# A change to a kernel

A Trainium2 kernel in Tile for eight cores. Each change is traced through the code before it is run; then its result is given, and at the end why.

## The inputs

From the reference program:

~~~python
D_MODEL = 1024
BATCH = 1
SEQ = 256
DEPTH = 2
D_FF = 2816
CHUNK = 128
A_GROUPS = 8
A_GROUP_DIM = 128
A_WIDTH = A_GROUPS * A_GROUP_DIM
B_HEAD_DIM = 64
B_WIDTH = D_MODEL
B_HEADS = B_WIDTH // B_HEAD_DIM
DECAY_LORA = 64
AAA_LORA = 64
MV_LORA = 32
GATE_WIDTH = 2 * D_MODEL
SHIFT_WIDTH_FIRST = 3 * B_WIDTH + DECAY_LORA + AAA_LORA
SHIFT_WIDTH_REST = SHIFT_WIDTH_FIRST + MV_LORA
IN_WIDTH_FIRST = GATE_WIDTH + 2 * A_WIDTH + SHIFT_WIDTH_FIRST
IN_WIDTH_REST = GATE_WIDTH + 2 * A_WIDTH + SHIFT_WIDTH_REST
NORM_EPS = 1e-6
LN_EPS = 1e-5
GN_EPS = 64e-5
kernel_name = "hybrid_gmlp_rwkv7_macaron"
_first_inputs = setup_float32
_narrow_inputs = setup_float32
~~~

The reference program's inputs, by name, type and shape, before any split over the cores:

~~~text
x: bfloat16 [1, 256, 1024]
w_in_first: bfloat16 [1024, 7296]
mu_first: bfloat16 [3200]
w_in_rest: bfloat16 [1, 1024, 7328]
mu_rest: bfloat16 [1, 3232]
rwkv_v0: bfloat16 [1, 1024]
rwkv_v2: bfloat16 [1, 32, 1024]
ffn1_norm: bfloat16 [2, 1024]
ffn1_w_gu: bfloat16 [2, 1024, 5632]
ffn1_w_down: bfloat16 [2, 2816, 1024]
mix_norm: bfloat16 [2, 1024]
sgu_ln_g: bfloat16 [2, 1024]
sgu_ln_b: bfloat16 [2, 1024]
sgu_w_s: bfloat16 [2, 8, 128, 128]
sgu_b_s: bfloat16 [2, 8, 128]
rwkv_w0: bfloat16 [2, 1024]
rwkv_w2: bfloat16 [2, 64, 1024]
rwkv_a0: bfloat16 [2, 1024]
rwkv_a2: bfloat16 [2, 64, 1024]
rwkv_k_k: bfloat16 [2, 1024]
rwkv_k_a: bfloat16 [2, 1024]
rwkv_r_k: bfloat16 [2, 16, 64]
rwkv_gn_g: bfloat16 [2, 1024]
rwkv_gn_b: bfloat16 [2, 1024]
w_proj_a: bfloat16 [2, 1024, 1024]
w_proj_b: bfloat16 [2, 1024, 1024]
w_out: bfloat16 [2, 1024, 1024]
ffn2_norm: bfloat16 [2, 1024]
ffn2_w_gu: bfloat16 [2, 1024, 5632]
ffn2_w_down: bfloat16 [2, 2816, 1024]
final_norm: bfloat16 [1024]
~~~

## The kernel

This version passes the check below.

~~~python
import math
from concourse import mybir
import concourse.bass as bass
BF = mybir.dt.bfloat16
F32 = mybir.dt.float32
ACT = mybir.ActivationFunctionType
ALU = mybir.AluOpType
AX = mybir.AxisListType
GROUPS = [list(range(8))]
ALL = ("core_a", "core_b", "hbm")
P = 128
EPS = 1e-6
C0 = math.sqrt(2.0 / math.pi)
CD = -0.5 * math.exp(-0.5)
def input_shard_spec():
    last = (None, ALL)
    return {
        "rwkv_v0": last,
        "rwkv_v2": (None, None, ALL),
        "ffn1_w_down": (None, ALL, None),
        "ffn2_w_down": (None, ALL, None),
        "sgu_ln_g": last,
        "sgu_ln_b": last,
        "sgu_w_s": (None, ALL, None, None),
        "sgu_b_s": (None, ALL, None),
        "rwkv_w0": last,
        "rwkv_w2": (None, None, ALL),
        "rwkv_a0": last,
        "rwkv_a2": (None, None, ALL),
        "rwkv_k_k": last,
        "rwkv_k_a": last,
        "rwkv_r_k": (None, ALL, None),
        "rwkv_gn_g": last,
        "rwkv_gn_b": last,
        "w_proj_a": (None, None, ALL),
        "w_proj_b": (None, None, ALL),
        "w_out": (None, ALL, None),
    }
V_W0, V_A0, V_V0, V_KK, V_KA = 0, 2, 4, 6, 8
V_GNG, V_GNB, V_LNG, V_LNB, V_RK = 10, 12, 14, 16, 18
V_MU = (20, 24)
V_MV = 28
NV = 29
V_NM, V_N2, V_N1 = 0, 2, 4
OFFS = {"r": 4096, "k": 5120, "v": 6144, "va": 3072, "u": 2048, "ga": 0, "gb": 1024}
def kernel(tc, ins, outs):
    from contextlib import ExitStack
    with ExitStack() as es:
        _body(es, tc, ins, outs)
def _body(es, tc, ins, outs):
    nc = tc.nc
    out = outs[0]
    pid = nc.sync.partition_id()
    pool = lambda name, bufs=1, **k: es.enter_context(tc.tile_pool(name=name, bufs=bufs, **k))
    cst = pool("cst")
    wts = pool("wts")
    rcv = pool("rcv")
    wkp = [pool("wka"), pool("wkb")]
    psp = [pool("psa", 4, space=bass.MemoryType.PSUM), pool("psb", 4, space=bass.MemoryType.PSUM)]
    def bank(h, shape, dt=F32):
        return psp[h].tile(shape, dt, name="bank")
    def sb(h, shape, dt, name, bufs=1):
        return wkp[h].tile(shape, dt, name=name, bufs=bufs)
    mm = nc.tensor.matmul
    act = nc.scalar.activation
    V = nc.vector
    sync = nc.sync
    adma = nc.scalar.dma_start
    sdma = sync.dma_start
    g = nc.gpsimd
    identf = cst.tile([P, P], F32, name="identf")
    V.memset(identf[:], 1.0)
    sel = lambda o, i, op, base, pat, cm, fill=0.0: g.affine_select(
        out=o, in_=i, compare_op=op, fill=fill, base=base, pattern=pat, channel_multiplier=cm)
    sel(identf[:], identf[:], ALU.is_equal, 0, [[-1, P]], 1)
    ident = cst.tile([P, P], BF, name="ident")
    V.tensor_copy(ident[:], identf[:])
    rowg = cst.tile([8, P], BF, name="rowg")
    adma(out=rowg[:], in_=ins["ffn1_norm"][0].rearrange("(k p) -> k p", k=8))
    xin = [cst.tile([P, 1024], BF, name=f"xin{h}") for h in range(2)]
    sdma(out=xin[0][:], in_=ins["x"][0, 0:P, :])
    adma(out=xin[1][:], in_=ins["x"][0, P:2 * P, :])
    W = {}
    ffw = []
    for i in range(3):
        t = {}
        for key in "gu":
            t[key] = wts.tile([P, 8, 384], BF, name=f"ff{key}{i}")
            V.memset(t[key][:, :, 352:384], 0.0)
        t["d"] = wts.tile([P, 3, 1024], BF, name=f"ffd{i}")
        ffw.append(t)
    chain = []
    def wdma(out, in_, throttle):
        i = sdma(out=out, in_=in_)
        if throttle and len(chain) >= 2:
            tc.add_manual_dep(i.ins, chain[-2].ins.name,
                              mybir.DependencyInfo(mybir.DependencyClass.Sync, mybir.DependencyReason.DATA))
        chain.append(i)
    def load_ffn(l, f, thr, slot):
        gu, dn = ins[f"{f}_w_gu"], ins[f"{f}_w_down"]
        t = ffw[slot]
        for key, base in (("g", 0), ("u", 2816)):
            src = gu[l, :, bass.ds(pid * 352 + base, 352)].rearrange("(k p) m -> p k m", p=P)
            n = 2 if thr else 4
            for q in range(0, 8, n):
                wdma(t[key][:, q:q + n, 0:352], src[:, q:q + n, :], thr)
        if thr:
            for q in range(2):
                wdma(t["d"][:, q, :], dn[l, q * P:(q + 1) * P, :], thr)
        else:
            wdma(t["d"][:, 0:2, :], dn[l, 0:2 * P, :].rearrange("(q p) m -> p q m", p=P), thr)
        wdma(t["d"][0:96, 2, :], dn[l, 256:352, :], thr)
        W[f, l] = t
    def load_in(l, thr, keys):
        src = ins["w_in_first"][:, :] if l == 0 else ins["w_in_rest"][0, :, :]
        nl = 128 if l == 0 else 160
        if ("in", l) not in W:
            pos = {"r": 0, "k": 128, "v": 256, "l": 384, "ga": 384 + nl, "gb": 512 + nl, "u": 640 + nl, "va": 768 + nl}
            W["in", l] = (wts.tile([P, 8, 896 + nl], BF, name="win"), pos)
        w, pos = W["in", l]
        for key in keys:
            if key == "l":
                wdma(w[:, :, 384:384 + nl], src[:, 7168:7168 + nl].rearrange("(k p) m -> p k m", p=P), thr)
            else:
                wdma(w[:, :, pos[key]:pos[key] + 128],
                     src[:, bass.ds(pid * 128 + OFFS[key], 128)].rearrange("(k p) m -> p k m", p=P), thr)
    def load_po(l, thr):
        pa = wts.tile([P, 2, 8, P], BF, name="wp")
        wdma(pa[:, 0], ins["w_proj_a"][l].rearrange("(k p) m -> p k m", p=P), thr)
        wdma(pa[:, 1], ins["w_proj_b"][l].rearrange("(k p) m -> p k m", p=P), thr)
        wo = wts.tile([P, 1024], BF, name="wo")
        wdma(wo[:], ins["w_out"][l], thr)
        W["p", l] = pa
        W["o", l] = wo
    load_ffn(0, "ffn1", False, 0)
    xsl = cst.tile([P, 2, P], BF, name="xsl")
    sdma(out=xsl[:], in_=ins["x"][0, :, bass.ds(pid * P, P)].rearrange("(h p) f -> p h f", p=P))
    rows = cst.tile([NV, P], BF, name="rows")
    V.memset(rows[:], 0.0)
    rowsn = cst.tile([6, P], BF, name="rowsn")
    for nm, r in (("mix_norm", V_NM), ("ffn2_norm", V_N2), ("ffn1_norm", V_N1)):
        sdma(out=rowsn[r:r + 2, :], in_=ins[nm][:, bass.ds(pid * P, P)])
    gfb = cst.tile([P, P], BF, name="gfb")
    load_in(0, True, ("l", "k", "r", "v"))
    for l in range(2):
        mu = ins["mu_first"][0:3200] if l == 0 else ins["mu_rest"][0, 0:3200]
        sdma(out=rows[V_MU[l]:V_MU[l] + 3, :],
             in_=mu[0:3072].rearrange("(j f) -> j f", j=3)[:, bass.ds(pid * P, P)])
    load_in(0, True, ("va", "u", "ga", "gb"))
    load_po(0, True)
    sdma(out=gfb[:], in_=ins["final_norm"][bass.ds(pid * P, P)].partition_broadcast(P))
    load_ffn(0, "ffn2", True, 1)
    load_ffn(1, "ffn1", True, 2)
    load_in(1, True, ("l", "k", "r", "v", "va", "u", "ga", "gb"))
    load_po(1, True)
    ones = cst.tile([P, P], BF, name="ones")
    V.memset(ones[:], 1.0)
    onesf = cst.tile([P, P], F32, name="onesf")
    V.memset(onesf[:], 1.0)
    m1 = cst.tile([P, 2, P], BF, name="m1")
    m2 = cst.tile([P, 3, P], BF, name="m2")
    V.memset(m1[:], -1.0)
    V.memset(m2[:], 1.0)
    V.memset(m2[:, 1, :], -1.0)
    sel(m1[:, 0, :], m1[:, 0, :], ALU.is_gt, 0, [[1, P]], -1)
    sel(m1[:, 1, :], m1[:, 1, :], ALU.is_gt, 0, [[-1, P]], 1)
    sel(m2[:, 0, :], m2[:, 0, :], ALU.is_gt, 0, [[1, P]], -1)
    sel(m2[:, 1, :], m2[:, 1, :], ALU.is_ge, 0, [[1, P]], -1)
    sel(m2[:, 2, :], m2[:, 2, :], ALU.is_ge, 0, [[1, P]], -1)
    low = cst.tile([P, P], BF, name="low")
    V.memset(low[:], 1.0)
    sel(low[:], low[:], ALU.is_ge, 0, [[-1, P]], 1)
    bd1 = cst.tile([P, P], BF, name="bd1")
    V.memset(bd1[:], 0.0)
    V.memset(bd1[0:64, 0:64], 1.0)
    V.memset(bd1[64:128, 64:128], 1.0)
    hsel = cst.tile([P, 2], BF, name="hsel")
    V.memset(hsel[:], 0.0)
    V.memset(hsel[0:64, 0:1], 1.0)
    V.memset(hsel[64:128, 1:2], 1.0)
    mhalf = cst.tile([P, 2], F32, name="mhalf")
    V.memset(mhalf[:], -0.5)
    ceps = cst.tile([P, 1], F32, name="ceps")
    V.memset(ceps[:], EPS / 8)
    def rsqrt(o, i, n=1):
        g.tensor_tensor(o, i, mhalf[:, 0:n], ALU.pow)
    wsl = cst.tile([P, 2, P], BF, name="wsl")
    bsbc = cst.tile([P, 2, P], BF, name="bsbc")
    w2p = [cst.tile([P, P], BF, name=f"w2p{l}") for l in range(2)]
    a2p = [cst.tile([P, P], BF, name=f"a2p{l}") for l in range(2)]
    v2 = cst.tile([32, P], BF, name="v2")
    for t in w2p + a2p:
        V.memset(t[:], 0.0)
    gdma = g.dma_start
    def load_small():
        for nm, r in (("rwkv_w0", V_W0), ("rwkv_a0", V_A0), ("rwkv_k_k", V_KK), ("rwkv_k_a", V_KA),
                      ("rwkv_gn_g", V_GNG), ("rwkv_gn_b", V_GNB)):
            gdma(out=rows[r:r + 2, :], in_=ins[nm][:, :])
        for nm, r in (("sgu_ln_g", V_LNG), ("sgu_ln_b", V_LNB)):
            gdma(out=rows[r:r + 2, :], in_=ins[nm][:, :])
        gdma(out=rows[V_RK:V_RK + 2, :], in_=ins["rwkv_r_k"].rearrange("l h d -> l (h d)"))
        gdma(out=rows[V_V0:V_V0 + 1, :], in_=ins["rwkv_v0"][:, :])
        for l in range(2):
            mu = ins["mu_first"][0:3200] if l == 0 else ins["mu_rest"][0, 0:3200]
            gdma(out=rows[V_MU[l] + 3:V_MU[l] + 4, :], in_=mu[3072:3200].rearrange("(o f) -> o f", o=1))
        gdma(out=rows[V_MV:V_MV + 1, 0:32], in_=ins["mu_rest"][0:1, 3200:3232])
        for l in range(2):
            gdma(out=w2p[l][0:64, :], in_=ins["rwkv_w2"][l])
            gdma(out=a2p[l][64:128, :], in_=ins["rwkv_a2"][l])
        gdma(out=wsl[:], in_=ins["sgu_w_s"].rearrange("l g t s -> t (l g) s"))
        gdma(out=bsbc[:], in_=ins["sgu_b_s"].rearrange("l g t -> (l g t)").partition_broadcast(P).rearrange("p (l t) -> p l t", l=2))
        gdma(out=v2[:], in_=ins["rwkv_v2"][0])
    col = lambda t, i: t[:, i:i + 1]
    T = {}
    def prep_norms():
        pt = bank(1, [P, 6], BF)
        nc.tensor.transpose(pt[:], rowsn[:], ident[:6, :6])
        nv = cst.tile([P, 6], F32, name="nv")
        V.tensor_copy(nv[:], pt[:])
        nh = cst.tile([P, 6], F32, name="nh")
        V.tensor_scalar(nh[:], nv[:], 0.5, None, ALU.mult)
        nq = cst.tile([P, 6], F32, name="nq")
        V.tensor_scalar(nq[:], nv[:], 0.25, None, ALU.mult)
        T.update(nv=nv, nh=nh, nq=nq)
    def prep_vectors():
        pt = bank(0, [P, NV], BF)
        nc.tensor.transpose(pt[:], rows[:], ident[:NV, :NV])
        vec = cst.tile([P, NV], F32, name="vec")
        V.tensor_copy(vec[:], pt[:])
        om = cst.tile([P, NV], F32, name="om")
        V.tensor_scalar(om[:], vec[:], -1.0, 1.0, ALU.mult, ALU.add)
        hv = cst.tile([P, NV], F32, name="hv")
        V.tensor_scalar(hv[:], vec[:], 0.5, None, ALU.mult)
        oka = cst.tile([P, 2], F32, name="oka")
        V.tensor_scalar(oka[:], hv[:, V_KA:V_KA + 2], -1.0, 1.0, ALU.mult, ALU.add)
        T.update(vec=vec, om=om, hv=hv, oka=oka)
    def prep_spatial():
        for l in range(2):
            V.tensor_mul(wsl[:, l, :], wsl[:, l, :], low[:])
            pw = bank(l, [P, P], BF)
            nc.tensor.transpose(pw[:], wsl[:, l, :], ident[:])
            t = cst.tile([P, P], BF, name=f"wsT{l}")
            V.tensor_copy(t[:], pw[:])
            pw2 = bank(l, [P, P])
            mm(pw2[:], lhsT=ones[:], rhs=t[:], start=True, stop=True)
            b = cst.tile([P, P], F32, name=f"sgb{l}")
            V.tensor_scalar(b[:], bsbc[:, l, :], 0.5, None, ALU.mult)
            V.scalar_tensor_tensor(b[:], pw2[:], col(T["hv"], V_LNB + l), b[:], ALU.mult, ALU.add)
            T["wsT", l] = t
            T["sgb", l] = b
    R = {}
    for h in range(2):
        for nm in ("x0", "x1", "x2", "p0", "p1", "p2", "ya", "yb"):
            R[nm, h] = rcv.tile([P, 8, P], BF, name=f"r{nm}{h}")
        for nm in ("t0", "t1", "t2"):
            R[nm, h] = rcv.tile([P, 8, 1], F32, name=f"r{nm}{h}")
        R["s", h] = rcv.tile([P, 8, 2], F32, name=f"rs{h}")
    NSEM = 2 * 24
    cc = es.enter_context(tc.collective(replica_groups=GROUPS, shared_outs=[t[:] for t in R.values()], sems=NSEM))
    free_sems = list(cc.sems)
    def send(dst, src, pat):
        s = free_sems.pop()
        cc.remote_dma_broadcast_einops(dst[:], src[:], remote_sem=s, **pat)
        cc.wait_inc(s, 16, acquire=[dst[:]])
    AG = dict(repeat="R p f -> S p R f")
    A2A = dict(rearrange="R p S f -> S p R f")
    vfirst = [cst.tile([P, P], BF, name=f"vfirst{h}") for h in range(2)]
    lsx = [cst.tile([P, P + 1], F32, name=f"lsx{h}") for h in range(2)]
    Q = [cst.tile([P, 5, P + 1], F32, name=f"q{h}") for h in range(2)]
    for h in range(2):
        V.memset(lsx[h][:, 0:1], 0.0)
    V.memset(Q[0][:, :, 0:1], 0.0)
    st = [dict(), dict()]
    def bcast(h, rs):
        pr = bank(h, [P, P])
        mm(pr[:], lhsT=rs[:].to_broadcast([P, P]), rhs=identf[:], start=True, stop=True)
        rsb = sb(h, [P, P], F32, "rsb")
        nc.scalar.copy(rsb[:], pr[:])
        return rsb
    def init(h):
        d = st[h]
        pT = bank(h, [P, 8, P], BF)
        for k in range(8):
            nc.tensor.transpose(pT[:, k, :], xin[h][:, k * P:(k + 1) * P], ident[:])
        hT = sb(h, [P, 8, P], BF, "part", 2)
        for q in (0, 4):
            V.tensor_mul(hT[:, q:q + 4], pT[:, q:q + 4], T["g8"][:, q:q + 4].unsqueeze(2).to_broadcast([P, 4, P]))
        sq0 = sb(h, [P, 8, P], BF, "part", 2)
        ss = sb(h, [P, 1], F32, "ss")
        act(sq0[:].rearrange("p k f -> p (k f)"), xin[h][:], ACT.Square, scale=1.0 / 32, accum_out=ss[:])
        V.tensor_scalar(ss[:], ss[:], EPS, None, ALU.add)
        rsqrt(ss[:], ss[:])
        d["rsc"] = ss
        d["xr"] = hT
    def init_x(h):
        d = st[h]
        px = bank(h, [P, P], BF)
        nc.tensor.transpose(px[:], xsl[:, h, :], ident[:])
        x = sb(h, [P, P], F32, "x", 2)
        V.tensor_copy(x[:], px[:])
        xg = sb(h, [P, P], F32, "xg")
        V.tensor_scalar(xg[:], x[:], col(T["nv"], V_NM), None, ALU.mult)
        d.update(x=x, xg=xg)
    def recv(h, n):
        d = st[h]
        ss = sb(h, [P, 1], F32, "ss")
        V.tensor_reduce(ss[:], R[f"t{n}", h][:].rearrange("p r o -> p (r o)"), AX.X, ALU.add)
        rs = sb(h, [P, 1], F32, "rs")
        rsqrt(rs[:], ss[:])
        d["rsc"] = rs
        d["xr"] = R[f"x{n}", h]
    def partials(h, make, dst):
        part = sb(h, [P, 8, P], BF, "part", 2)
        for a, b, eng in ((0, 4, nc.scalar.copy), (4, 6, V.tensor_copy), (6, 8, nc.scalar.copy)):
            pd = bank(h, [P, b - a, P])
            for m in range(a, b):
                make(pd[:, m - a, :], m)
            eng(part[:, a:b, :], pd[:])
            if a == 0:
                yield
        send(dst, part, A2A)
        yield
    def gather(h, n, scale, gi, gnext):
        d = st[h]
        rp = R[f"p{n}", h]
        pm = bank(h, [P, P])
        for r in range(8):
            mm(pm[:], lhsT=ident[:], rhs=rp[:, r, :], start=(r == 0), stop=(r == 7))
        gs = T["nq"] if scale == 0.25 else T["nh"]
        pl = sb(h, [P, P], BF, "pl")
        V.scalar_tensor_tensor(pl[:], pm[:], col(gs, gi), d["xg"][:], ALU.mult, ALU.add)
        send(R[f"x{n}", h], pl, AG)
        yield
        xn = sb(h, [P, P], F32, "x", 2)
        V.scalar_tensor_tensor(xn[:], pm[:], scale, d["x"][:], ALU.mult, ALU.add)
        sq = sb(h, [P, P], BF, "xsq")
        act(sq[:], xn[:], ACT.Square, scale=1.0 / 32)
        pss = bank(h, [P, 1])
        mm(pss[:], lhsT=sq[:], rhs=ones[:, 0:1], start=True, stop=True)
        tl = sb(h, [P, 1], F32, "tl1")
        act(tl[:], pss[:], ACT.Identity, bias=ceps[:])
        send(R[f"t{n}", h], tl, AG)
        d["x"] = xn
        if gnext is not None:
            xg = sb(h, [P, P], F32, "xg")
            V.tensor_scalar(xg[:], xn[:], col(T["nv"], gnext), None, ALU.mult)
            d["xg"] = xg
        else:
            px = bank(h, [P, P])
            nc.tensor.transpose(px[:], xn[:], identf[:])
            xt = sb(h, [P, P], F32, "xg")
            nc.scalar.copy(xt[:], px[:])
            d["xt"] = xt
        yield
    def ffn(h, l, f, n):
        d = st[h]
        w = W[f, l]
        xr = d["xr"]
        def proj(o, key, m):
            for k in range(8):
                mm(o, lhsT=w[key][:, k, m * P:(m + 1) * P], rhs=xr[:, k, :], start=(k == 0), stop=(k == 7))
        pg = [bank(h, [P, 2, P]), bank(h, [P, 1, P])]
        for m in range(3):
            proj(pg[m // 2][:, m % 2, :], "g", m)
            if m == 1:
                rsb = bcast(h, d["rsc"])
        yield
        parts = ((0, 2), (2, 3))
        rbn = lambda n: rsb[:].unsqueeze(1).to_broadcast([P, n, P])
        gz = sb(h, [P, 3, P], F32, "gz")
        th = sb(h, [P, 3, P], BF, "th")
        for i, (b, e) in enumerate(parts):
            V.tensor_mul(gz[:, b:e, :], pg[i][:], rbn(e - b))
            act(th[:, b:e, :], gz[:, b:e, :], ACT.Tanh, scale=0.5)
        g2 = sb(h, [P, 3, P], F32, "g2")
        V.tensor_mul(g2[:], gz[:], rbn(3))
        pu = [bank(h, [P, 2, P]), bank(h, [P, 1, P])]
        for m in range(3):
            proj(pu[m // 2][:, m % 2, :], "u", m)
        s1 = sb(h, [P, 3, P], F32, "s1")
        a = sb(h, [P, 3, P], BF, "act")
        for b, e in parts:
            V.scalar_tensor_tensor(s1[:, b:e, :], th[:, b:e, :], 1.0, g2[:, b:e, :], ALU.add, ALU.mult)
        for i, (b, e) in enumerate(parts):
            V.tensor_mul(a[:, b:e, :], s1[:, b:e, :], pu[i][:])
        yield
        def make(o, m):
            for k in range(3):
                kp = P if k < 2 else 96
                mm(o, lhsT=w["d"][:kp, k, m * P:(m + 1) * P], rhs=a[:kp, k, :], start=(k == 0), stop=(k == 2))
        yield from partials(h, make, R[f"p{n}", h])
    def mix1(h, l):
        d = st[h]
        vec, om, hv, oka = T["vec"], T["om"], T["hv"], T["oka"]
        w, pos = W["in", l]
        mu0 = V_MU[l]
        xr, q = d["xr"], Q[h]
        rbn = lambda n: rsb[:].unsqueeze(1).to_broadcast([P, n, P])
        def proj(o, key, n=P, off=0):
            for k in range(8):
                c = pos[key] + off
                mm(o, lhsT=w[:, k, c:c + n], rhs=xr[:, k, :], start=(k == 0), stop=(k == 7))
        pa = bank(h, [P, 2, P])
        proj(pa[:, 0, :], "l")
        proj(pa[:, 1, :], "k")
        rsb = bcast(h, d["rsc"])
        V.tensor_mul(q[:, 0:2, 1:P + 1], pa[:], rbn(2))
        yield
        pb = bank(h, [P, 2, P])
        proj(pb[:, 0, :], "r")
        proj(pb[:, 1, :], "v")
        def shift(j, i, name, n=P):
            t = sb(h, [P, P], F32, "sh", 2)
            act(t[:n], q[:n, j, 1:P + 1], ACT.Copy, scale=om[:n, i:i + 1])
            o = sb(h, [P, P], BF, name)
            V.scalar_tensor_tensor(o[:n], q[:n, j, 0:P], vec[:n, i:i + 1], t[:n], ALU.mult, ALU.add)
            return o
        lo = shift(0, mu0 + 3, "lo")
        act(lo[0:64, :], lo[0:64, :], ACT.Tanh)
        kx = shift(1, mu0 + 1, "kx")
        k2 = sb(h, [P, P], BF, "k2")
        act(k2[:], kx[:], ACT.Square, scale=col(vec, V_KK + l))
        yield
        pz = bank(h, [P, 2, P])
        mm(pz[:, 0, :], lhsT=w2p[l][:], rhs=lo[:], start=True, stop=True)
        mm(pz[:, 1, :], lhsT=a2p[l][:], rhs=lo[:], start=True, stop=True)
        tw = sb(h, [P, P], F32, "tw")
        act(tw[:], pz[:, 0, :], ACT.Tanh, scale=0.5, bias=col(hv, V_W0 + l))
        ta = sb(h, [P, P], F32, "ta")
        act(ta[:], pz[:, 1, :], ACT.Tanh, scale=0.5, bias=col(hv, V_A0 + l))
        ls = lsx[h]
        V.tensor_tensor_scan(ls[:, 1:P + 1], tw[:], onesf[:], 0.0, ALU.add, ALU.add)
        nm = sb(h, [P, 2], F32, "nm")
        V.tensor_scalar(nm[:, 1:2], ls[:, 64:65], CD, None, ALU.mult)
        V.tensor_scalar(nm[:, 0:1], ls[:, 64:65], -CD, None, ALU.mult)
        e2 = sb(h, [P, P], F32, "e2")
        act(e2[:], ls[:, 1:P + 1], ACT.Exp, scale=-CD, bias=nm[:, 1:2])
        e1 = sb(h, [P, P + 1], F32, "e1")
        act(e1[:], ls[:], ACT.Exp, scale=CD, bias=nm[:, 0:1])
        pn = bank(h, [P, 2])
        mm(pn[:], lhsT=k2[:], rhs=hsel[:], start=True, stop=True)
        rn = sb(h, [P, 2], F32, "rn")
        V.tensor_scalar(rn[:], pn[:], 1e-24, None, ALU.max)
        rb = sb(h, [P, 2], BF, "rb")
        with nc.allow_low_precision("bf16 keys"):
            V.reciprocal(rb[:], rn[:])
        pva = bank(h, [P, P])
        for k in range(8):
            mm(pva[:], lhsT=xr[:, k, :], rhs=w[:, k, pos["va"]:pos["va"] + P], start=(k == 0), stop=(k == 7))
        yield
        prn = bank(h, [P, P])
        for i in range(2):
            mm(prn[64 * i:64 * i + 64, :], lhsT=rb[:, i:i + 1].to_broadcast([P, 64]), rhs=ident[:], start=True, stop=True)
        b1 = sb(h, [P, P], F32, "b1")
        V.scalar_tensor_tensor(b1[:], ta[:], 1.0, e2[:], ALU.add, ALU.mult)
        V.scalar_tensor_tensor(b1[:], kx[:], hv[:, V_KK + l:V_KK + l + 1], b1[:], ALU.mult, ALU.mult)
        al = sb(h, [P, P], BF, "al")
        V.scalar_tensor_tensor(al[:], kx[:], col(vec, V_KK + l), e1[:, 0:P], ALU.mult, ALU.mult)
        bke = sb(h, [P, 2, P], BF, "bke")
        V.tensor_mul(bke[:, 0, :], prn[:], b1[:])
        fa = sb(h, [P, P], F32, "fa")
        act(fa[:], ta[:], ACT.Identity, scale=hv[:, V_KA + l:V_KA + l + 1], bias=oka[:, l:l + 1])
        pu = bank(h, [P, P])
        proj(pu[:], "u")
        yield
        hs = (slice(0, 64), slice(64, 128))
        nat, kat = [], []
        for i in range(2):
            s = hs[i]
            pgm = bank(h, [P, 2, P])
            mm(pgm[:, 0, :], lhsT=bke[s, 0, :], rhs=al[s, :], start=True, stop=True)
            mm(pgm[:, 1, :], lhsT=al[s, :], rhs=bke[s, 0, :], start=True, stop=True)
            t = sb(h, [P, 2, P], BF, f"na{i}")
            V.tensor_mul(t[:], pgm[:], m1[:])
            nat.append(t)
        V.tensor_mul(q[:, 2:4, 1:P + 1], pb[:], rbn(2))
        rx = shift(2, mu0 + 0, "rx")
        vx = shift(3, mu0 + 2, "vx")
        z = sb(h, [P, 2, P], F32, "z")
        stt = sb(h, [P, 2], F32, "stt")
        gg = {}
        def gelu(j):
            zz = z[:, j, :]
            zq = sb(h, [P, P], F32, "zq", 2)
            act(zq[:], zz, ACT.Square, scale=math.sqrt(0.044715))
            V.scalar_tensor_tensor(zq[:], zq[:], 1.0, zz, ALU.add, ALU.mult)
            act(zq[:], zq[:], ACT.Tanh, scale=C0)
            gj = sb(h, [P, P], F32, f"ge{j}")
            kw = dict(accum_out=stt[:, 0:1]) if j == 1 else {}
            V.scalar_tensor_tensor(gj[:], zq[:], 1.0, zz, ALU.add, ALU.mult, **kw)
            gg[j] = gj
        act(z[:, 1, :], pva[:], ACT.Copy, scale=d["rsc"][:])
        gelu(1)
        gq = sb(h, [P, P], BF, "gq")
        act(gq[:], gg[1][:], ACT.Square, accum_out=stt[:, 1:2])
        send(R["s", h], stt, AG)
        if l == 1:
            pc = bank(h, [P, P])
            proj(pc[0:32, :], "l", 32, P)
            V.tensor_mul(q[0:32, 4, 1:P + 1], pc[0:32, :], rsb[0:32, :])
            mx = shift(4, V_MV, "mx", 32)
        yield
        if l == 1:
            pv = bank(h, [P, P])
            mm(pv[:], lhsT=v2[:], rhs=mx[0:32, :], start=True, stop=True)
            tv = sb(h, [P, P], F32, "tv")
            act(tv[:], pv[:], ACT.Tanh, scale=0.5, bias=col(hv, V_V0))
            dv = sb(h, [P, P], F32, "dv")
            V.tensor_sub(dv[:], vfirst[h][:], vx[:])
            V.scalar_tensor_tensor(dv[:], tv[:], 1.0, dv[:], ALU.add, ALU.mult)
            V.scalar_tensor_tensor(vx[:], dv[:], 0.5, vx[:], ALU.mult, ALU.add)
        else:
            nc.scalar.copy(vfirst[h][:], vx[:])
        if h == 0:
            V.tensor_copy(Q[1][:, 0:4, 0:1], q[:, 0:4, P:P + 1])
            if l == 1:
                V.tensor_copy(Q[1][0:32, 4, 0:1], q[0:32, 4, P:P + 1])
        kp = sb(h, [P, P], F32, "kp")
        V.tensor_mul(kp[:], kx[:], fa[:])
        V.tensor_mul(bke[:, 1, :], kp[:], e2[:])
        ro = sb(h, [P, P], BF, "ro")
        V.tensor_mul(ro[:], rx[:], e1[:, 1:P + 1])
        ptr = bank(h, [P, 3, P], BF)
        tok = sb(h, [P, 3, P], BF, "tok")
        nc.tensor.transpose(ptr[:, 0, :], vx[:], ident[:])
        if h == 0:
            nc.tensor.transpose(ptr[:, 1, :], bke[:, 1, :], ident[:])
            nc.tensor.transpose(ptr[:, 2, :], bke[:, 0, :], ident[:])
            nc.scalar.copy(tok[:, 0:2, :], ptr[:, 0:2, :])
            act(tok[:, 2, :], ptr[:, 2, :], ACT.Copy, scale=-1.0)
        else:
            nc.scalar.copy(tok[:, 0, :], ptr[:, 0, :])
        for i in range(2):
            s = hs[i]
            pgm = bank(h, [P, 3, P])
            mm(pgm[:, 0, :], lhsT=bke[s, 1, :], rhs=al[s, :], start=True, stop=True)
            mm(pgm[:, 1, :], lhsT=bke[s, 0, :], rhs=ro[s, :], start=True, stop=True)
            mm(pgm[:, 2, :], lhsT=bke[s, 1, :], rhs=ro[s, :], start=True, stop=True)
            t = sb(h, [P, 3, P], BF, f"ka{i}")
            V.tensor_mul(t[:], pgm[:], m2[:])
            kat.append(t)
        if h == 0:
            dl = sb(h, [P, 1], F32, "dl")
            act(dl[:], ls[:, P:P + 1], ACT.Exp, scale=CD, bias=nm[:, 0:1])
            d["dl"] = dl
        else:
            em = sb(h, [P, 1], F32, "em")
            act(em[:], ls[:, 64:65], ACT.Exp, scale=CD)
            cb = sb(h, [P, 1], F32, "cb")
            V.tensor_mul(cb[:], em[:], st[0]["dl"][:])
            st[0]["cb"] = cb
        d.update(al=al, ro=ro, nat=nat, kat=kat, tok=tok, gv=gg[1])
        yield
        pg = bank(h, [P, 2, P])
        proj(pg[:, 0, :], "ga")
        proj(pg[:, 1, :], "gb")
        bo = sb(h, [P, P], BF, "bo")
        V.scalar_tensor_tensor(bo[:], rx[:], col(vec, V_RK + l), kp[:], ALU.mult, ALU.mult)
        pbn = bank(h, [P, P])
        mm(pbn[:], lhsT=bd1[:], rhs=bo[:], start=True, stop=True)
        V.tensor_mul(z[:, 0, :], pu[:], rsb[:])
        gelu(0)
        bon = sb(h, [P, P], F32, "bon")
        V.tensor_mul(bon[:], pbn[:], vx[:])
        act(bon[:], bon[:], ACT.Identity, bias=col(vec, V_GNB + l))
        tg = sb(h, [P, 2, P], F32, "tg")
        V.tensor_mul(tg[:], pg[:], rbn(2))
        act(tg[:], tg[:], ACT.Tanh, scale=0.5)
        d.update(gu=gg[0], tg=tg, bon=bon)
        yield
    def spatial(h, l):
        d = st[h]
        sr = sb(h, [P, 2], F32, "sr")
        V.tensor_reduce(sr[:], R["s", h][:].rearrange("p r s -> p s r"), AX.X, ALU.add)
        mv = sb(h, [P, 4], F32, "mv")
        V.tensor_scalar(mv[:, 0:2], sr[:], 1.0 / 1024, None, ALU.mult)
        V.tensor_mul(mv[:, 2:3], mv[:, 0:1], mv[:, 0:1])
        V.tensor_sub(mv[:, 3:4], mv[:, 1:2], mv[:, 2:3])
        V.tensor_scalar(mv[:, 3:4], mv[:, 3:4], 0.0, 4e-5, ALU.max, ALU.add)
        rv = sb(h, [P, 1], F32, "rv")
        rsqrt(rv[:], mv[:, 3:4])
        vn = sb(h, [P, P], BF, "vn")
        V.tensor_scalar(vn[:], d["gv"][:], mv[:, 0:1], rv[:], ALU.subtract, ALU.mult)
        psg = bank(h, [P, P])
        mm(psg[:], lhsT=vn[:], rhs=T["wsT", l][:], start=True, stop=True)
        sg = sb(h, [P, P], F32, "sg")
        V.scalar_tensor_tensor(sg[:], psg[:], col(T["hv"], V_LNG + l), T["sgb", l][:], ALU.mult, ALU.add)
        ya = sb(h, [P, P], BF, "ya")
        V.tensor_mul(ya[:], sg[:], d["gu"][:])
        send(R["ya", h], ya, AG)
        yield
    hs = (slice(0, 64), slice(64, 128))
    def neumann(h, l):
        d = st[h]
        nat, kat, tok = d["nat"], d["kat"], d["tok"]
        xt = [nat[i][:, 0, :] for i in range(2)]
        xl = [nat[i][:, 1, :] for i in range(2)]
        if h == 0:
            pr = bank(h, [P, P])
            for i in range(2):
                mm(pr[:, hs[i]], lhsT=kat[i][:, 0, :], rhs=tok[:, 0, hs[i]], start=True, stop=True)
            u = sb(h, [P, P], BF, "u", 2)
            nc.scalar.copy(u[:], pr[:])
            yield
        else:
            mt = sb(h, [P, 2, P], BF, "mt", 2)
            for i in range(2):
                V.tensor_add(mt[:, i, :], nat[i][:, 0, :], ident[:])
        def apply_u():
            nonlocal u
            pm = bank(h, [P, P])
            for i in range(2):
                mm(pm[:, hs[i]], lhsT=xt[i], rhs=u[:, hs[i]], start=True, stop=True)
            un = sb(h, [P, P], BF, "u", 2)
            V.tensor_add(un[:], pm[:], u[:])
            u = un
        for it in range(1, 7):
            last = it == 6
            px = [bank(h, [P, 2, P]) for i in range(2)]
            for i in range(2):
                if not last or h == 1:
                    mm(px[i][:, 0, :], lhsT=xt[i], rhs=xl[i], start=True, stop=True)
                if not last or h == 0:
                    mm(px[i][:, 1, :], lhsT=xl[i], rhs=xt[i], start=True, stop=True)
            if h == 0:
                apply_u()
            xs = []
            for i in range(2):
                x2 = sb(h, [P, 2, P], BF, f"xx{i}", 2)
                cp = nc.scalar.copy
                if not last:
                    cp(x2[:], px[i][:])
                else:
                    cp(x2[:, 1 - h, :], px[i][:, 1 - h, :])
                xs.append(x2)
            xl = [t[:, 0, :] for t in xs]
            xt = [t[:, 1, :] for t in xs]
            if h == 1:
                pm = bank(h, [P, 2, P])
                for i in range(2):
                    mm(pm[:, i, :], lhsT=xl[i], rhs=mt[:, i, :], start=True, stop=True)
                mn = sb(h, [P, 2, P], BF, "mt", 2)
                V.tensor_add(mn[:], pm[:], mt[:])
                mt = mn
            yield
        if h == 0:
            apply_u()
            d["u"] = u
        else:
            d["mt"] = mt
        yield
    def wkv_out(h, l):
        d = st[h]
        kat, tok, ro = d["kat"], d["tok"], d["ro"]
        if h == 0:
            u = d["u"]
            pst = bank(h, [P, P])
            mm(pst[:], lhsT=tok[:, 1, :], rhs=tok[:, 0, :], start=True, stop=False)
            mm(pst[:], lhsT=tok[:, 2, :], rhs=u[:], start=False, stop=True)
            s0 = sb(h, [P, P], BF, "s0")
            V.scalar_tensor_tensor(s0[:], pst[:], d["cb"][:], bd1[:], ALU.mult, ALU.mult)
            d["s0"] = s0
        else:
            s0 = st[0]["s0"]
            pr = bank(h, [P, P])
            mm(pr[:], lhsT=d["al"][:], rhs=s0[:], start=True, stop=False)
            for i in range(2):
                mm(pr[:, hs[i]], lhsT=kat[i][:, 0, :], rhs=tok[:, 0, hs[i]], start=False, stop=(i == 1))
            rr = sb(h, [P, P], BF, "u", 2)
            nc.scalar.copy(rr[:], pr[:])
            pu = bank(h, [P, P])
            for i in range(2):
                mm(pu[:, hs[i]], lhsT=d["mt"][:, i, :], rhs=rr[:, hs[i]], start=True, stop=True)
            u = sb(h, [P, P], BF, "u", 2)
            nc.scalar.copy(u[:], pu[:])
            yield
        py = bank(h, [P, P])
        if h == 1:
            mm(py[:], lhsT=ro[:], rhs=s0[:], start=True, stop=False)
        for i in range(2):
            mm(py[:, hs[i]], lhsT=kat[i][:, 2, :], rhs=tok[:, 0, hs[i]], start=(h == 0), stop=False)
            mm(py[:, hs[i]], lhsT=kat[i][:, 1, :], rhs=u[:, hs[i]], start=False, stop=(h == 0 or i == 1))
        bs = sb(h, [P, 2, 6], F32, "bs")
        ba = sb(h, [P, 2, 2], F32, "ba")
        for i in range(2):
            V.bn_stats(bs[:, i, :], py[:, hs[i]])
        for i in range(2):
            V.bn_aggr(ba[:, i, :], bs[:, i, :])
        yv = sb(h, [P, 2], F32, "yv")
        V.tensor_scalar(yv[:], ba[:, :, 1], 64e-5, None, ALU.add)
        yr = sb(h, [P, 2], F32, "yr")
        rsqrt(yr[:], yv[:], 2)
        yn = sb(h, [P, P], BF, "yn")
        for i in range(2):
            V.tensor_scalar(yn[:, hs[i]], py[:, hs[i]], ba[:, i, 0:1], yr[:, i:i + 1], ALU.subtract, ALU.mult)
        yield
        pt = bank(h, [P, P], BF)
        nc.tensor.transpose(pt[:], yn[:], ident[:])
        yb = sb(h, [P, P], BF, "yb")
        V.scalar_tensor_tensor(yb[:], pt[:], col(T["vec"], V_GNG + l), d["bon"][:], ALU.mult, ALU.add)
        send(R["yb", h], yb, AG)
        yield
    def merge(h, l):
        d = st[h]
        wp, wo, tg = W["p", l], W["o", l], d["tg"]
        pp = []
        for a, nm in ((0, "ya"), (1, "yb")):
            pa = bank(h, [P, P])
            for r in range(8):
                mm(pa[:], lhsT=wp[:, a, r, :], rhs=R[nm, h][:, r, :], start=(r == 0), stop=(r == 7))
            mg = sb(h, [P, P], F32, f"mg{a}")
            V.scalar_tensor_tensor(mg[:], tg[:, a, :], 1.0, pa[:], ALU.add, ALU.mult)
            pp.append(mg)
            yield
        mb = sb(h, [P, P], BF, "mb")
        V.tensor_add(mb[:], pp[0][:], pp[1][:])
        yield from partials(h, lambda o, m: mm(o, lhsT=wo[:, m * P:(m + 1) * P], rhs=mb[:], start=True, stop=True), R["p1", h])
    def last_gather(h):
        d = st[h]
        rp = R["p2", h]
        pm = bank(h, [P, P])
        for r in range(8):
            mm(pm[:], lhsT=rp[:, r, :], rhs=ident[:], start=(r == 0), stop=(r == 7))
        xn = sb(h, [P, P], F32, "x", 2)
        V.scalar_tensor_tensor(xn[:], pm[:], 0.25, d["xt"][:], ALU.mult, ALU.add)
        sq = sb(h, [P, P], BF, "xsq")
        tl = sb(h, [P, 1], F32, "tl1")
        act(sq[:], xn[:], ACT.Square, scale=1.0 / 32, accum_out=tl[:])
        pl = sb(h, [P, P], BF, "pl")
        V.tensor_mul(pl[:], xn[:], gfb[:])
        send(R["t2", h], tl, AG)
        send(R["x2", h], pl, AG)
        yield
    def finish(h):
        ss = sb(h, [P, 1], F32, "ss")
        V.tensor_reduce(ss[:], R["t2", h][:].rearrange("p r o -> p (r o)"), AX.X, ALU.add)
        V.tensor_scalar(ss[:], ss[:], EPS, None, ALU.add)
        rs = sb(h, [P, 1], F32, "rs")
        rsqrt(rs[:], ss[:])
        fo = sb(h, [P, 8, P], BF, "part", 2)
        V.tensor_scalar(fo[:, 0:4, :], R["x2", h][:, 0:4, :], rs[:], None, ALU.mult)
        act(fo[:, 4:8, :], R["x2", h][:, 4:8, :], ACT.Copy, scale=rs[:])
        for q in range(2):
            sdma(out=out[0, h * P:(h + 1) * P, 512 * q:512 * q + 512],
                 in_=fo[:, 4 * q:4 * q + 4, :].rearrange("p r f -> p (r f)"))
    def run(gen, n=99):
        for _ in range(n):
            if next(gen, 0) == 0:
                return
    def both(main, side, order):
        for c in order:
            run(main if c == "m" else side, 1)
        run(main)
        run(side)
    NEXT = {0: (0.25, V_NM, V_N2), 1: (0.5, V_N2, V_N1), 2: (0.25, V_N1, V_NM)}
    def gath(h, l, n):
        sc, gi, gn = NEXT[n]
        gi += l if n < 2 else 1
        gn = None if (l == 1 and n == 1) else (gn + l if n == 0 else gn + 1)
        return gather(h, n, sc, gi, gn)
    es.enter_context(tc.manual_schedule(engines={mybir.EngineType.PE, mybir.EngineType.Pool}))
    A, B = 0, 1
    pg8 = bank(0, [P, 8], BF)
    nc.tensor.transpose(pg8[:], rowg[:], ident[:8, :8])
    g8 = cst.tile([P, 8], F32, name="g8")
    V.tensor_copy(g8[:], pg8[:])
    T["g8"] = g8
    init(A)
    init(B)
    load_small()
    def weave(order, **gens):
        for t in order.split():
            if t[0] == "!":
                gens[t[1:]]()
            elif t[-1] == "*":
                run(gens[t[:-1]])
            else:
                run(gens[t], 1)
    side = iter(())
    for l in range(2):
        if l == 1:
            recv(A, 2)
        weave("f f s f s f*", f=ffn(A, l, "ffn1", 0), s=side)
        run(side)
        if l == 0:
            prep_norms()
            init_x(A)
            init_x(B)
        else:
            recv(B, 2)
        weave("f f s f s f*", f=ffn(B, l, "ffn1", 0), s=(gA := gath(A, l, 0)))
        run(gA)
        recv(A, 0)
        def prep():
            if l == 0:
                load_ffn(1, "ffn2", True, 0)
                prep_spatial()
        if l == 0:
            prep_vectors()
        weave("a gB a gB* a a !prep a !recvB b a b nA nA a* b nA nA b nA sA* nA b nA nA* b oA nB b* nB oA nB sB* nB oA* nB nB* "
              "jA oB jA oB jB jA oB* jA* gA jB jB gA* jB*",
              a=mix1(A, l), b=mix1(B, l), gB=gath(B, l, 0), nA=neumann(A, l), nB=neumann(B, l),
              sA=spatial(A, l), sB=spatial(B, l), oA=wkv_out(A, l), oB=wkv_out(B, l),
              jA=merge(A, l), jB=merge(B, l), gA=gath(A, l, 1), recvB=lambda: recv(B, 0), prep=prep)
        recv(A, 1)
        weave("f f s f s f*", f=ffn(A, l, "ffn2", 2), s=(gB := gath(B, l, 1)))
        run(gB)
        recv(B, 1)
        if l == 0:
            weave("f f s f s f*", f=ffn(B, l, "ffn2", 2), s=(gA := gath(A, l, 2)))
            run(gA)
            side = gath(B, l, 2)
        else:
            weave("f f s f f*", f=ffn(B, l, "ffn2", 2), s=last_gather(A))
            run(last_gather(B))
            finish(A)
            finish(B)
~~~

## The check

Each version is built for the chip and then run in the instruction-level simulator with its race detector on. The run must end, and the outputs must be finite and agree with the reference within bounds. A version can fail by a data race, a semaphore race, a deadlock, NaN or inf, wrong values, a read of memory that it has not written, or a refusal by the build. The simulator fills memory that was never written with NaN and refuses most reads of bytes that still belong to an earlier tile. Tile gives a tile its slot at its first write; tiles of one tag take their slots in the order in which the code first writes them, while other ready work may be reordered; a deadlock over slots is found when the kernel is built.

## Change 1, to the kernel above

~~~diff
--- before.py
+++ after.py
@@ -204,6 +204,7 @@
             mu = ins["mu_first"][0:3200] if l == 0 else ins["mu_rest"][0, 0:3200]
             gdma(out=rows[V_MU[l] + 3:V_MU[l] + 4, :], in_=mu[3072:3200].rearrange("(o f) -> o f", o=1))
         gdma(out=rows[V_MV:V_MV + 1, 0:32], in_=ins["mu_rest"][0:1, 3200:3232])
+    def load_small2():
         for l in range(2):
             gdma(out=w2p[l][0:64, :], in_=ins["rwkv_w2"][l])
             gdma(out=a2p[l][64:128, :], in_=ins["rwkv_a2"][l])
@@ -236,15 +237,15 @@
         T.update(vec=vec, om=om, hv=hv, oka=oka)
     def prep_spatial():
         for l in range(2):
-            V.tensor_mul(wsl[:, l, :], wsl[:, l, :], low[:])
+            g.tensor_tensor(wsl[:, l, :], wsl[:, l, :], low[:], ALU.mult)
+            b = cst.tile([P, P], F32, name=f"sgb{l}")
+            g.tensor_scalar(b[:], bsbc[:, l, :], 0.5, None, ALU.mult)
             pw = bank(l, [P, P], BF)
             nc.tensor.transpose(pw[:], wsl[:, l, :], ident[:])
             t = cst.tile([P, P], BF, name=f"wsT{l}")
             V.tensor_copy(t[:], pw[:])
             pw2 = bank(l, [P, P])
             mm(pw2[:], lhsT=ones[:], rhs=t[:], start=True, stop=True)
-            b = cst.tile([P, P], F32, name=f"sgb{l}")
-            V.tensor_scalar(b[:], bsbc[:, l, :], 0.5, None, ALU.mult)
             V.scalar_tensor_tensor(b[:], pw2[:], col(T["hv"], V_LNB + l), b[:], ALU.mult, ALU.add)
             T["wsT", l] = t
             T["sgb", l] = b
@@ -405,6 +406,8 @@
         proj(pa[:, 1, :], "k")
         rsb = bcast(h, d["rsc"])
         V.tensor_mul(q[:, 0:2, 1:P + 1], pa[:], rbn(2))
+        if h == 0:
+            V.tensor_copy(Q[1][:, 0:2, 0:1], q[:, 0:2, P:P + 1])
         yield
         pb = bank(h, [P, 2, P])
         proj(pb[:, 0, :], "r")
@@ -437,6 +440,16 @@
         act(e2[:], ls[:, 1:P + 1], ACT.Exp, scale=-CD, bias=nm[:, 1:2])
         e1 = sb(h, [P, P + 1], F32, "e1")
         act(e1[:], ls[:], ACT.Exp, scale=CD, bias=nm[:, 0:1])
+        if h == 0:
+            dl = sb(h, [P, 1], F32, "dl")
+            act(dl[:], ls[:, P:P + 1], ACT.Exp, scale=CD, bias=nm[:, 0:1])
+            d["dl"] = dl
+        else:
+            em = sb(h, [P, 1], F32, "em")
+            act(em[:], ls[:, 64:65], ACT.Exp, scale=CD)
+            cb = sb(h, [P, 1], F32, "cb")
+            V.tensor_mul(cb[:], em[:], st[0]["dl"][:])
+            st[0]["cb"] = cb
         pn = bank(h, [P, 2])
         mm(pn[:], lhsT=k2[:], rhs=hsel[:], start=True, stop=True)
         rn = sb(h, [P, 2], F32, "rn")
@@ -473,7 +486,10 @@
             t = sb(h, [P, 2, P], BF, f"na{i}")
             V.tensor_mul(t[:], pgm[:], m1[:])
             nat.append(t)
+        d["nat"] = nat
         V.tensor_mul(q[:, 2:4, 1:P + 1], pb[:], rbn(2))
+        if h == 0:
+            V.tensor_copy(Q[1][:, 2:4, 0:1], q[:, 2:4, P:P + 1])
         rx = shift(2, mu0 + 0, "rx")
         vx = shift(3, mu0 + 2, "vx")
         z = sb(h, [P, 2, P], F32, "z")
@@ -498,6 +514,8 @@
             pc = bank(h, [P, P])
             proj(pc[0:32, :], "l", 32, P)
             V.tensor_mul(q[0:32, 4, 1:P + 1], pc[0:32, :], rsb[0:32, :])
+            if h == 0:
+                V.tensor_copy(Q[1][0:32, 4, 0:1], q[0:32, 4, P:P + 1])
             mx = shift(4, V_MV, "mx", 32)
         yield
         if l == 1:
@@ -511,10 +529,6 @@
             V.scalar_tensor_tensor(vx[:], dv[:], 0.5, vx[:], ALU.mult, ALU.add)
         else:
             nc.scalar.copy(vfirst[h][:], vx[:])
-        if h == 0:
-            V.tensor_copy(Q[1][:, 0:4, 0:1], q[:, 0:4, P:P + 1])
-            if l == 1:
-                V.tensor_copy(Q[1][0:32, 4, 0:1], q[0:32, 4, P:P + 1])
         kp = sb(h, [P, P], F32, "kp")
         V.tensor_mul(kp[:], kx[:], fa[:])
         V.tensor_mul(bke[:, 1, :], kp[:], e2[:])
@@ -539,17 +553,7 @@
             t = sb(h, [P, 3, P], BF, f"ka{i}")
             V.tensor_mul(t[:], pgm[:], m2[:])
             kat.append(t)
-        if h == 0:
-            dl = sb(h, [P, 1], F32, "dl")
-            act(dl[:], ls[:, P:P + 1], ACT.Exp, scale=CD, bias=nm[:, 0:1])
-            d["dl"] = dl
-        else:
-            em = sb(h, [P, 1], F32, "em")
-            act(em[:], ls[:, 64:65], ACT.Exp, scale=CD)
-            cb = sb(h, [P, 1], F32, "cb")
-            V.tensor_mul(cb[:], em[:], st[0]["dl"][:])
-            st[0]["cb"] = cb
-        d.update(al=al, ro=ro, nat=nat, kat=kat, tok=tok, gv=gg[1])
+        d.update(al=al, ro=ro, kat=kat, tok=tok, gv=gg[1])
         yield
         pg = bank(h, [P, 2, P])
         proj(pg[:, 0, :], "ga")
@@ -592,17 +596,11 @@
     hs = (slice(0, 64), slice(64, 128))
     def neumann(h, l):
         d = st[h]
-        nat, kat, tok = d["nat"], d["kat"], d["tok"]
+        nat = d["nat"]
         xt = [nat[i][:, 0, :] for i in range(2)]
         xl = [nat[i][:, 1, :] for i in range(2)]
-        if h == 0:
-            pr = bank(h, [P, P])
-            for i in range(2):
-                mm(pr[:, hs[i]], lhsT=kat[i][:, 0, :], rhs=tok[:, 0, hs[i]], start=True, stop=True)
-            u = sb(h, [P, P], BF, "u", 2)
-            nc.scalar.copy(u[:], pr[:])
-            yield
-        else:
+        u = None
+        if h == 1:
             mt = sb(h, [P, 2, P], BF, "mt", 2)
             for i in range(2):
                 V.tensor_add(mt[:, i, :], nat[i][:, 0, :], ident[:])
@@ -622,7 +620,7 @@
                     mm(px[i][:, 0, :], lhsT=xt[i], rhs=xl[i], start=True, stop=True)
                 if not last or h == 0:
                     mm(px[i][:, 1, :], lhsT=xl[i], rhs=xt[i], start=True, stop=True)
-            if h == 0:
+            if h == 0 and it > 1:
                 apply_u()
             xs = []
             for i in range(2):
@@ -633,6 +631,15 @@
                 else:
                     cp(x2[:, 1 - h, :], px[i][:, 1 - h, :])
                 xs.append(x2)
+            if h == 0 and it == 1:
+                yield
+                kat, tok = d["kat"], d["tok"]
+                pr = bank(h, [P, P])
+                for i in range(2):
+                    mm(pr[:, hs[i]], lhsT=kat[i][:, 0, :], rhs=tok[:, 0, hs[i]], start=True, stop=True)
+                u = sb(h, [P, P], BF, "u", 2)
+                nc.scalar.copy(u[:], pr[:])
+                apply_u()
             xl = [t[:, 0, :] for t in xs]
             xt = [t[:, 1, :] for t in xs]
             if h == 1:
@@ -783,6 +790,7 @@
         weave("f f s f s f*", f=ffn(A, l, "ffn1", 0), s=side)
         run(side)
         if l == 0:
+            load_small2()
             prep_norms()
             init_x(A)
             init_x(B)
@@ -797,8 +805,8 @@
                 prep_spatial()
         if l == 0:
             prep_vectors()
-        weave("a gB a gB* a a !prep a !recvB b a b nA nA a* b nA nA b nA sA* nA b nA nA* b oA nB b* nB oA nB sB* nB oA* nB nB* "
-              "jA oB jA oB jB jA oB* jA* gA jB jB gA* jB*",
+        weave("a gB a a gB* !recvB a !prep b a nA b a nA b nA b nA a* b nA sA* nA b nA b nA* oA nB b* nB oA nB sB* nB oA* nB nB* "
+              "jA oB jA oB jA jB oB* jA* gA jB gA* jB*",
               a=mix1(A, l), b=mix1(B, l), gB=gath(B, l, 0), nA=neumann(A, l), nB=neumann(B, l),
               sA=spatial(A, l), sB=spatial(B, l), oA=wkv_out(A, l), oB=wkv_out(B, l),
               jA=merge(A, l), jB=merge(B, l), gA=gath(A, l, 1), recvB=lambda: recv(B, 0), prep=prep)
~~~

### Trace

1. Hunks, in diff order.
 - `load_small` is cut; `load_small2` holds the gdma loads of `w2p`, `a2p`, `wsl`, `bsbc`, `v2`.
 - `prep_spatial`: the mask multiply and the `sgb` scaling move from Vector to Pool, ahead of the transpose.
 - `mix1` stage 1: copies `Q[1][:, 0:2, 0:1]`.
 - Stage 3: `dl`, or `em`/`cb`, now computed here.
 - Stage 5: `d["nat"] = nat`, the copy of `Q[1]` rows 2:4, and for l=1 row 4.
 - Stage 6: the old Q copy and the `dl`/`cb` block go; `nat` leaves `d.update`.
 - `neumann`: for h=0, `pr` and `u` move into trip 1, after a new yield.
 - Main: `load_small2()` is called after the first FFN of A at l=0; the weave string is new.

2. Does every late load precede its first reader in program order? `load_small2()` runs before `prep_norms()`. Readers: `mm(pz[:, 0, :], lhsT=w2p[l][:], ...)` in stage 3, `wsl`/`bsbc` in `prep`, `v2` in stage 6 of l=1. All come after the weave starts. `prep_vectors` reads only `rows`, and every `rows` load stays in `load_small`, which is called after `init(B)`. The `w2p` and `a2p` memsets were traced far earlier. Nothing is read before its load is traced, so Tile has a write to order against.

3. Pool operands. `g.tensor_tensor(wsl..., wsl..., low..., ALU.mult)`: all SBUF, bf16, [128,128]. `g.tensor_scalar(b[:], bsbc[:, l, :], 0.5, None, ALU.mult)`: SBUF bf16 to SBUF fp32. The Trainium skill's PSUM page bars GpSimd from PSUM; `pw` and `pw2` are still read by Vector alone. Then `V.scalar_tensor_tensor(b[:], pw2[:], ..., b[:], ...)` has one PSUM tensor, within that page's limit for VectorE. `b` is written by Pool before this in-place use. `T["hv"]` exists, since `prep_vectors()` precedes the weave.

4. The weave, expanded by trip. mix1 has 7 yields, neumann(0) now: trip 1a, trip 1b, trips 2..6, final. Tokens: a1, gB1, a2, a3, gB*, recvB, a4, prep, b1, a5, nA1, b2, a6, nA2, b3, nA3, b4, nA4, a7*, b5, nA5, sA*, nA6, b6, nA7, b7, nA*, oA1, nB1, b*, nB2, oA2, nB3, sB*, nB4, oA*, nB5, nB*, jA1, oB1, jA2, oB2, jA3, jB1, oB3*, jA4*, gA1, jB2, gA2*, jB*.

5. Does neumann(0) see the right dictionary entries, especially at l=1 where old ones remain? nA1 starts the body: `nat = d["nat"]`, written in a5, just before. It then yields without touching kat. nA2 reads `d["kat"], d["tok"]`, set at the end of a6, which comes just before. Stale l=0 lists are therefore never picked up. For B, `nat` is set at b5 and nB1 comes after b7.

6. Does the algebra hold? Formerly: u0, then in trip 1 `apply_u` with xt = nat. Now in trip 1b: `pr`, u0, then `apply_u()` while `xt` still names nat, since `xt = [t[:, 1, :] for t in xs]` comes after. Trip 2 has `it > 1`, so `apply_u` uses the squared xt. Trip 6 forms `px[:, 1]` only, and the final `apply_u` uses it. The number of applications is 1+5+1 = 7, as before. `u = None` gives `nonlocal u` its binding; it is replaced before use.

7. Slots for `u` (2) and `xx0`/`xx1` (2). nA2: u0 in one, un in the other; trip 2's un takes u0's slot once the add of trip 1 is done. Trip 1's xx is read by trip 2's px and `apply_u`; trip 3's xx needs that slot, and both readers come earlier. No cycle.

8. PSUM of A, four banks. a2: pb live to a5. a3: pz, pn go; pva live to a5. a4: prn goes; pu live to a7. Three are held at prep: `bank(0)` pw, then pw2 in the fourth; pw2's matmul needs `t`, the copy that frees pw. a5: pgm0 takes the fourth, pgm1 waits for the `nat` multiply, which depends on nothing later in PE order. pb and pva are then freed by Vector and Scalar, so nA1's px0, px1 fit beside pu. a6: ptr and two pgm beside pu. nA2: pr, pm beside pu. nA3, nA4: px0, px1, pm with pu make exactly four, and pm's matmul needs only xt and u of the previous trip. a7: pg, pbn, then pu is freed. No tile waits on a later PE instruction.

9. PSUM of B. gB finishes before prep's `bank(1)` tiles and before b1. b2..b5 repeat A's pattern: pb, pva, pu, one rotating. nB1 starts after b7 frees pu. jB1's pa is freed by its `mg0` multiply before oB3's pt needs more.

10. Q edge columns. b2 reads `Q[1][:, 0..1, 0:P]` by `shift(0)`, `shift(1)`; column 0 was written in a1, after `V.tensor_mul(q[:, 0:2, 1:P + 1], ...)`. b5 reads rows 2, 3; written in a5. Row 4 at l=1: 32 partitions written in a5 after the `pc` multiply, read by `shift(4, V_MV, "mx", 32)` in b5. Index P is the last of P+1 columns. At l=1 the a1 write overwrites column 0 that l=0's b2 read: one tile, tracked by Tile.

11. `dl` and `cb`. In a3, `ls` and `nm` are already written before the new `act(dl...)`. b3 reads `st[0]["dl"]`, set at a3 of the same layer. oA1 reads `d["cb"]`, set at b3, before. The l=1 `dl` write waits only for the l=0 b3 multiply, and `cb` only for oA of l=0. The tags have one slot each and no crossing waits.

12. recvB earlier: Pool's `rsqrt(rs)` now waits for remote t0 of B ahead of prep's Pool work, and PE's transposes in prep wait for that. t0 is sent in gB2, whose PE work (`pss`) precedes a4 on every core. b1 binds `d["xr"]` after recvB. No core needs a4 or later work to send t0, so no ring of waits closes. The slots `ss` and `rs` of B had their last readers in ffn(B).

13. Merge tail. jB1 reads `R["ya", 1]`, sent at sB*. jB2 reads `R["yb", 1]`, sent at oB3, before. jA2 reads `R["yb", 0]`, sent at oA2. gA1 reads `R["p1", 0]`, sent by jA4*. `part` has two slots in each half's own pool, so jA's and jB's do not share them. Sends remain 12 per half and layer, 48 in all against `NSEM = 48`, popped in one order on all cores.

14. Could a fast core's l=1 write hit a slow core's unfinished l=0 read? x0 of B is last read by b7's projections; the core's yb send depends on later matmuls, and the skill's TensorE page gives matmuls program-order completion. Others need that yb before they reach l=1's gB1. `R["s"]` is reduced before ya is sent; ya and yb are read before p1 is sent. Each reuse is behind a full exchange.

15. Weighing. No fault was followed to a failure. The riskiest new access is nA2's read of `d["kat"]`/`d["tok"]` after the early start; it is closed by the a6 token standing directly before nA2. Next is the Q edge copy, closed by a1 before b2 and by a5 before b5. The forecast is that the version passes.

Verdict before the run: it passes the check (chance of passing: 89 in 100).

### Result

The version passed the check.

## Why change 1 passed

A near version read memory that it had not written, or went out of bounds:

~~~text
concourse.bass_interp.WorkerFailure: Worker process crashed during simulation: 1 (exit code 1), 2 (exit code 1), 3 (exit code 1), 4 (exit code 1), 5 (exit code 1), 6 (exit code 1), 7 (exit code 1), 8 (exit code 1)
Worker 1 raised RuntimeError: Attempt to read data for sbuf tensor q1_283 (id: 75) accessed memory that's partially uninitialized
(The other workers' errors are in this exception's `raised`, and on stderr.)
~~~

From that version to this one:

~~~diff
--- before.py
+++ after.py
@@ -407,4 +407,6 @@
         rsb = bcast(h, d["rsc"])
         V.tensor_mul(q[:, 0:2, 1:P + 1], pa[:], rbn(2))
+        if h == 0:
+            V.tensor_copy(Q[1][:, 0:2, 0:1], q[:, 0:2, P:P + 1])
         yield
         pb = bank(h, [P, 2, P])
@@ -487,4 +489,6 @@
         d["nat"] = nat
         V.tensor_mul(q[:, 2:4, 1:P + 1], pb[:], rbn(2))
+        if h == 0:
+            V.tensor_copy(Q[1][:, 2:4, 0:1], q[:, 2:4, P:P + 1])
         rx = shift(2, mu0 + 0, "rx")
         vx = shift(3, mu0 + 2, "vx")
@@ -511,4 +515,6 @@
             proj(pc[0:32, :], "l", 32, P)
             V.tensor_mul(q[0:32, 4, 1:P + 1], pc[0:32, :], rsb[0:32, :])
+            if h == 0:
+                V.tensor_copy(Q[1][0:32, 4, 0:1], q[0:32, 4, P:P + 1])
             mx = shift(4, V_MV, "mx", 32)
         yield
@@ -524,8 +530,4 @@
         else:
             nc.scalar.copy(vfirst[h][:], vx[:])
-        if h == 0:
-            V.tensor_copy(Q[1][:, 0:4, 0:1], q[:, 0:4, P:P + 1])
-            if l == 1:
-                V.tensor_copy(Q[1][0:32, 4, 0:1], q[0:32, 4, P:P + 1])
         kp = sb(h, [P, P], F32, "kp")
         V.tensor_mul(kp[:], kx[:], fa[:])
~~~

The easiest place to break is column 0 of `Q[1]`, the token before half B's first. Only `V.memset(Q[0][:, :, 0:1], 0.0)` clears such a column; B's must be copied from A. The new weave runs `... b a nA b a nA ...`: B's stage 2 now comes before A's stage 6. B's stage 2 calls `shift(0, mu0 + 3, "lo")` and `shift(1, mu0 + 1, "kx")`, which read `q[:n, j, 0:P]`, column 0 included.

In the near version `V.tensor_copy(Q[1][:, 0:4, 0:1], q[:, 0:4, P:P + 1])` still stood in stage 6. At l=0 B's stage 1 had filled only columns 1 to P of rows 0 and 1, so the read met unwritten bytes: "sbuf tensor q1_283 ... partially uninitialized". The message does not print the reader; `shift(0, ...)` in b2 is the likely one. Tile orders a read only behind writes already traced.

Here `V.tensor_copy(Q[1][:, 0:2, 0:1], q[:, 0:2, P:P + 1])` runs in A's stage 1, right after the multiply that makes its source, four A stages before b2. In the kernel before the change the stage 6 copy was safe: its weave put the sixth `a` step before the second `b` step.

At l=1 the near version would have read layer 0's leftover column (not run). The rule, no read of unwritten memory, comes from the check and the message.

The trace in hindsight. The forecast was right. Step 10 decided it: it set b2's read of column 0 against the write in a1, the very pair the near version broke. Step 15 placed this second, behind the `kat` read.

Step 2 is false in "every `rows` load stays in `load_small`": the three rows from `V_MU[l]` of each layer, six in all, are loaded earlier by `sdma` in the body. They still precede `prep_vectors`, so the conclusion stands. Step 12 is inexact about `ss`: at l=1 B's `ss` was last read by `rsqrt(rs[:], ss[:])` in `recv(B, 2)`, and only `rs` by `ffn(B)`; that reader is earlier still, so no wait closes.

Recounts agree: 8 `neumann(0)` yields, 7 applications, 48 sends. The build settles the slot orders of steps 8 and 9, which rested on reasoning about the scheduler; the simulator's pass is no proof for the chip.

To carry over. When a weave string is reordered so that one half starts earlier, list every buffer the other half hands it, and check that each handover's write is traced in an earlier token than the first read, boundary columns included.
